# A change to a kernel

A Trainium2 kernel in Tile. Each change is traced through the code before it is run; then its result is given, and at the end why.

## The inputs

From the reference program:

~~~python
D_MODEL = 1024
BATCH = 1
SEQ = 2048
DEPTH = 1
CHUNK = 64
N_META = 16
Q_BLOCK = 128
D_MIX = D_MODEL
D_POOL = D_MIX // 2
POOL_WINDOWS = (2, 4, 8, 16)
N_POOL_GROUPS = len(POOL_WINDOWS)
POOL_GROUP = D_POOL // N_POOL_GROUPS
N_HEADS = 4
QK_NOPE = 128
QK_ROPE = 64
V_HEAD = 128
D_ATTN = N_HEADS * V_HEAD
Q_LORA = 256
KV_LORA = 128
ROPE_THETA = 10000.0
EPS = 1e-6
SPLIT_POINTS = (D_POOL, 2 * D_POOL, 2 * D_POOL + Q_LORA,
                2 * D_POOL + Q_LORA + KV_LORA,
                2 * D_POOL + Q_LORA + KV_LORA + QK_ROPE)
D_IN = 2 * D_POOL + Q_LORA + KV_LORA + QK_ROPE + D_ATTN
kernel_name = "hymba_pool_mla_hybrid"
_drawn_inputs = setup_inputs
def setup_inputs(seed: int = 0) -> dict:
    key = jax.random.key(seed)
    ks = jax.random.split(key, 16)
    f32 = jnp.float32
    def nrm(k, shape, scale):
        return jax.random.normal(k, shape, f32) * scale
    return {
        "x": nrm(ks[0], (BATCH, SEQ, D_MODEL), 1.0),
        "meta_tokens": nrm(ks[1], (N_META, D_MODEL), 1.0),
        "norm_g": 1.0 + nrm(ks[2], (DEPTH, D_MODEL), 0.02),
        "w_in": nrm(ks[3], (DEPTH, D_MODEL, D_IN), D_MODEL ** -0.5),
        "q_norm_g": 1.0 + nrm(ks[4], (DEPTH, Q_LORA), 0.02),
        "w_q_b": nrm(ks[5], (DEPTH, Q_LORA, N_HEADS * (QK_NOPE + QK_ROPE)), Q_LORA ** -0.5),
        "kv_norm_g": 1.0 + nrm(ks[6], (DEPTH, KV_LORA), 0.02),
        "w_kv_b": nrm(ks[7], (DEPTH, KV_LORA, N_HEADS * (QK_NOPE + V_HEAD)), KV_LORA ** -0.5),
        "pool_w": nrm(ks[8], (DEPTH, N_POOL_GROUPS, POOL_GROUP, POOL_GROUP), POOL_GROUP ** -0.5),
        "pool_scale": 1.0 + nrm(ks[9], (DEPTH, D_POOL), 0.02),
        "w_out": nrm(ks[10], (DEPTH, D_MIX, D_MODEL), D_MIX ** -0.5),
        "final_norm_g": 1.0 + nrm(ks[11], (D_MODEL,), 0.02),
    }
def setup_inputs(seed=0):
    import zlib
    import numpy as np
    out = dict(_drawn_inputs(seed))
    spreads = {}
    factors = {'meta_tokens': 5.875,
     'norm_g': 5.569,
     'q_norm_g': 8.0,
     'kv_norm_g': 8.0,
     'pool_scale': 8.0,
     'final_norm_g': 2.827}
    for name, (base, spread) in spreads.items():
        noise = np.random.default_rng([zlib.crc32(name.encode()), seed]).standard_normal(out[name].shape)
        drawn = base * np.exp(spread * noise) if base else spread * noise
        out[name] = __import__('jax').numpy.asarray(drawn.astype(out[name].dtype))
    for name, factor in factors.items():
        out[name] = (out[name] * factor).astype(out[name].dtype)
    return out
~~~

## The kernel

This version passes the check below. Parts that the changes do not touch are left out, as marked.

~~~python
from contextlib import ExitStack
import numpy as np
import concourse.bass as bass
import concourse.tile as tile
from concourse import mybir
from concourse.masks import make_identity
F32 = mybir.dt.float32
F32R = mybir.dt.float32r
F16 = mybir.dt.float16
I32 = mybir.dt.int32
AF = mybir.ActivationFunctionType
ALU = mybir.AluOpType
AX = mybir.AxisListType
P = 128
D = 1024
SEQ = 2048
META = 16
L = SEQ + META
H = 4
CH = 64
KT = D // P
NJ = (L + P - 1) // P
G = 256
NG = SEQ // G
EPS = 1e-6
ALPHA = float(192.0 ** -0.5)
WINDOWS = (2, 4, 8, 16)
SV = float(2.0 ** 8)
UNSCALE = float(2.0 ** -9)
LNP = float(14.0 * np.log(2.0))
LPOOL = (0, 1, 1, 1, 1)
KLO = 1024
PGT = 4
A_ROWS = (0, 0, 0, 1, 1, 1, 1, 1, 1, 1, 1, 1, 1)
A_LAG = 0
B1_LAG = 1
B2_LAG = 0
ATT1 = (2, 4, 2)
ATT2 = (4, 4, 7)
# ... lines 40 to 52 stand in the diff
PTM = 1
XLP = 5
LASTP = ((0, 512), (512, 256), (768, 256))
N_WARM = 18
UB = 2
RB = 1
# ... lines 59 to 68 stand in the diff
    for i in range(n):
        nc.tensor.matmul(ps[:, i * P:(i + 1) * P], lhsT=cols[:, i:i + 1].broadcast_to([P, P]), rhs=ident, start=True, stop=True)
    nc.vector.reduce_max(out=out, in_=ps[:, :n * P].rearrange("p (n q) -> p n q", n=n), axis=AX.X)
def power_scale(nc, mx, inv, sc, up):
    nc.vector.tensor_scalar(out=inv, in0=mx, scalar1=float(2.0 ** -60), scalar2=None, op0=ALU.max)
    iv, sv = inv.bitcast(I32), sc.bitcast(I32)
    nc.vector.tensor_scalar(out=iv, in0=iv, scalar1=0x7F800000, scalar2=None, op0=ALU.bitwise_and)
    nc.vector.tensor_scalar(out=sv, in0=iv, scalar1=-1.0, scalar2=float((254 + up) << 23), op0=ALU.mult, op1=ALU.add)
def hymba(tc, hT, hcat, tab, w_tok, w_m, w_out, wqT, wqr, wkT, wv, pool_w,
          gains, gkv, gfin, out):
# ... lines 79 to 81 left out
    def open_pool(name, bufs=1, side=None, space=None):
        kw = dict(name=name, bufs=bufs)
        if not space:
            kw["reuse_waits"] = "tile"
        if side:
            kw["side"] = side
        if space:
            kw["space"] = space
        cm = tc.tile_pool(**kw)
        return cm, cm.__enter__()
    def close_pool(cm):
        cm.__exit__(None, None, None)
    ps_cm, psp = open_pool("psp", space=PSUM)
    def bank(tag, name):
        return psp.tile([P, 512], F32, name=name, tag=tag, bufs=NS if tag == "s" else 8 - NS)
    dr_cm, drp = open_pool("drp", space=bass.MemoryType.DRAM)
    const_cm, cp = open_pool("const", side="left")
    zero = cp.tile([P, 256], F16, name="zero")
    nc.vector.memset(zero, 0.0)
    pz = bank("m", "pz")
    for i in range(N_WARM):
        nc.tensor.matmul(pz[:, :256], lhsT=zero[:, :P], rhs=zero, start=True, stop=True)
    ident = cp.tile([P, P], F32, name="ident")
    make_identity(nc, ident)
    expo = cp.tile([P, 2], F32, name="expo")
    nc.gpsimd.memset(expo, -0.5)
    inv2 = cp.tile([P, 2], F32, name="inv2")
    nc.gpsimd.memset(inv2[:, 0:1], 1.0 / 256.0)
    nc.gpsimd.memset(inv2[:, 1:2], 1.0 / 128.0)
    gains_t = cp.tile([P, KT + 2 + 1 + H], F32, name="gains_t")
    nc.scalar.dma_start(out=gains_t, in_=gains)
    gin_t, gq_t, gkv_t, psc_t = gains_t[:, 0:8], gains_t[:, 8:10], gains_t[:, 10:11], gains_t[:, 11:15]
    warm = cp.tile([P, 1], F32, name="warm")
    nc.scalar.activation(out=warm, in_=expo[:, 0:1], func=AF.Exp)
    psh_t = cp.tile([P, H], F32, name="psh_t")
    nc.vector.tensor_scalar(out=psh_t, in0=psc_t, scalar1=0.5, scalar2=None, op0=ALU.mult)
    rall = cp.tile([P, 18], F32, name="rall")
    nc.gpsimd.memset(rall, 1.0)
    gxs = cp.tile([P, KT], F32, name="gxs")
    ginv = cp.tile([P, 1], F32, name="ginv")
    wsc = cp.tile([P, 12], F32, name="wsc")
# ... lines 123 to 128 stand in the diff
    kx_cm, kx = open_pool("kx", side="right")
    khi = kx.tile([P, 2, 2, L - KLO], F32R, name="khi", tag="khi", bufs=1, padded_shape=[P, 2, 2, 1088])
    vh = kv.tile([P, NJ, P], F16, name="vh")
    vl = kv.tile([P, NJ, P], F16, name="vl")
    vc = kv.tile([P, NJ - 1, P], F16, name="vc")
    nc.gpsimd.memset(vc, 0.0)
    weh = kv.tile([P, 2, H, P], F32R, name="weh")
    wel = kv.tile([P, 2, H, P], F32R, name="wel")
    wrh = kv.tile([P, 2, G], F32R, name="wrh")
    wrl = kv.tile([P, 2, G], F32R, name="wrl")
# ... lines 139 to 142 left out
    q_cm, qp = open_pool("qp", side="left")
    att1_cm, att1 = open_pool("att1", side="left")
    a_cm, ap = open_pool("ph0", side="right")
    xb = {}
    def load_tile(j):
        c0 = j * P
        T = min(P, L - c0)
        raw = ap.tile([P, KT, P], F32, name=f"raw{j}", tag="raw", bufs=2)
        xb[j] = (T, raw)
        nc.sync.dma_start(out=raw[:, :, :T], in_=hT[:, :, c0:c0 + T])
    def load_rest(j):
        c0 = j * P
        T, raw = xb[j]
        xt = ap.tile([P, D], F32, name=f"xt{j}", tag="xt", bufs=2)
        nc.sync.dma_start(out=xt[:T], in_=hcat[c0:c0 + T, :])
        tb = ap.tile([P, 2, 64], F32, name=f"tb{j}", tag="tb", bufs=TBB)
        nc.sync.dma_start(out=tb[:T], in_=tab[c0:c0 + T].rearrange("t (a b) -> t a b", a=2))
        xb[j] = (T, raw, xt, tb)
    wth = ap.tile([P, KT, 448], F32R, name="wth")
    wtl = ap.tile([P, KT, 448], F32R, name="wtl")
    p0 = {}
    for j in range(4):
        p0[j] = (None, None, bank("s", f"tok{j}"))
        xb[j] = (P, None)
    for c in range(4):
        wpool, wtag, wbufs = ((ap, "xt", 2), (qp, "oh", 1), (ap, "xt", 2), (qp, "ol", 1))[c]
        wraw = wpool.tile([P, 2, 448], F32, name=f"wraw{c}", tag=wtag, bufs=wbufs, padded_shape=[P, 2, 512])
        xraw, xh0, xl0 = ((ap if c < 2 else qp).tile([P, 2, 512], d, name=f"{n}0_{c}", tag=t if c < 2 else t2, bufs=2)
                          for n, d, t, t2 in (("raw", F32, "raw", "qr"), ("xh", F32R, "xh", "qh"), ("xl", F32R, "xl", "ql")))
        for k0, k1 in ((0, 1), (1, 2)) if c == 0 else ((0, 2),):
            nc.sync.dma_start(out=wraw[:, k0:k1], in_=w_tok[:, 2 * c + k0:2 * c + k1])
            nc.sync.dma_start(out=xraw[:, k0:k1], in_=hT[:, 2 * c + k0:2 * c + k1, 0:512])
        for e in range(2):
            k = 2 * c + e
            nc.scalar.mul(out=wth[:, k], in_=wraw[:, e], mul=gin_t[:, k:k + 1])
            if k == 0:
                nc.vector.tensor_copy(out=xh0[:, e], in_=xraw[:, e])
            else:
                nc.scalar.copy(out=xh0[:, e], in_=xraw[:, e])
            nc.vector.scalar_tensor_tensor(out=wtl[:, k], in0=wraw[:, e], scalar=gin_t[:, k:k + 1],
                                           in1=f(wth[:, k]), op0=ALU.mult, op1=ALU.subtract)
            nc.vector.tensor_sub(out=xl0[:, e], in0=xraw[:, e], in1=f(xh0[:, e]))
            for i, j in [(i, j) for i in range(3) for j in range(4)] if k == 0 else [(i, j) for j in range(4) for i in range(3)]:
                js = slice(j * P, j * P + P)
                for a, w in (((xh0, wth), (xh0, wtl), (xl0, wth))[i],):
                    nc.tensor.matmul(p0[j][2][:, :448], lhsT=a[:, e, js], rhs=w[:, k], start=k + i == 0, stop=k == KT - 1 and i == 2)
# ... lines 189 to 199 left out
                cq[s] = cap.tile([P, 2, 512], F32, name=f"cq{s}", tag="ca", bufs=5)
# ... lines 201 to 203 left out
    def phase0(j):
        T, raw = xb[j]
        xh = ap.tile([P, KT, P], F32R, name=f"xh{j}", tag="xh", bufs=2)
        xl = ap.tile([P, KT, P], F32R, name=f"xl{j}", tag="xl", bufs=2)
        ps = bank("s", f"tok{j}")
        p0[j] = (xh, xl, ps)
        nc.scalar.copy(out=xh[:, :, :T], in_=raw[:, :, :T])
# ... lines 211 to 216 left out
    def post0(j):
        T, raw, xt, tb = xb.pop(j)
        ps = p0.pop(j)[2]
        r = rall[:T, j:j + 1]
        ss = ap.tile([P, 1], F32, name=f"ss{j}", tag="ss", bufs=3)
# ... lines 222 to 241 left out
        nc.scalar.mul(out=vh[:T, j], in_=u[:T, 256:384], mul=SV)
# ... lines 243 to 246 left out
        c0 = j * P
        for (s, r0, o2, n2) in cq_parts(c0, T):
            nc.vector.tensor_copy(out=cq[s][:, :, r0:r0 + n2], in_=pt[:, 0:2, o2:o2 + n2])
        for t, b0, b1 in ((klo, 0, KLO + META), (khi, KLO, L)):
# ... lines 251 to 259 left out
    def prep_attention():
# ... lines 261 to 270 left out
        nc.vector.tensor_scalar(out=gqa, in0=gq_t, scalar1=ALPHA, scalar2=None, op0=ALU.mult)
        nc.vector.tensor_scalar(out=gks, in0=gkv_t, scalar1=UNSCALE, scalar2=None, op0=ALU.mult)
        nc.vector.tensor_tensor(out=wk_r, in0=wk_r, in1=gk_bc.rearrange("p (o c) -> p o c", o=1).broadcast_to([P, H, P]), op=ALU.mult)
        for i in range(2):
            pw = bank("m", f"we{i}").rearrange("p (h c) -> p h c", h=H)
            for h in range(H):
                nc.tensor.matmul(pw[:, h], lhsT=wq_r[:, h, i * P:(i + 1) * P], rhs=wk_r[:, h], start=True, stop=True)
            nc.scalar.mul(out=weh[:, i], in_=pw, mul=gqa[:, i:i + 1])
            nc.vector.scalar_tensor_tensor(out=wel[:, i], in0=pw, scalar=gqa[:, i:i + 1], in1=f(weh[:, i]), op0=ALU.mult, op1=ALU.subtract)
            nc.scalar.mul(out=wrh[:, i], in_=wr_r[:, i], mul=gqa[:, i:i + 1])
            nc.vector.scalar_tensor_tensor(out=wrl[:, i], in0=wr_r[:, i], scalar=gqa[:, i:i + 1], in1=f(wrh[:, i]), op0=ALU.mult, op1=ALU.subtract)
        nc.scalar.mul(out=wvh, in_=wv_r, mul=gks[:, 0:1])
        nc.vector.scalar_tensor_tensor(out=wvl, in0=wv_r, scalar=gks[:, 0:1], in1=f(wvh), op0=ALU.mult, op1=ALU.subtract)
    qs = {}
    def qprep(g):
        c, o = cq[g // 2], (g % 2) * G
        ch = qp.tile([P, 2, G], F32R, name=f"ch{g}", tag="ch", bufs=1)
        cl = qp.tile([P, 2, G], F32R, name=f"cl{g}", tag="cl", bufs=1)
        nc.scalar.copy(out=ch, in_=c[:, :, o:o + G])
        nc.vector.tensor_sub(out=cl, in0=c[:, :, o:o + G], in1=f(ch))
# ... lines 291 to 293 left out
        for hp in range(2):
            ps = bank(QB, f"qa{g}_{hp}").rearrange("p (h c t) -> p h c t", h=2, c=4)
# ... lines 296 to 303 left out
            nc.scalar.copy(out=dst, in_=ps)
            nc.vector.tensor_sub(out=ql[:, :, 2 * hp:2 * hp + 2].rearrange("p c h t -> p h c t"), in0=ps, in1=f(dst))
        tb = qp.tile([P, 2, 2, 64], F32, name=f"qtb{g}", tag="qtb", bufs=1)
        nc.sync.dma_start(out=tb, in_=tab[META + g * G:META + (g + 1) * G].rearrange("(s t) (a b) -> t s a b", s=2, a=2))
        ps = bank(QB, f"qp{g}")
# ... lines 309 to 314 left out
        p5 = ps.rearrange("p (s h d) -> p s h d", s=2, h=H)
        ra = qp.tile([P, 2, H, 64], F32, name=f"qra{g}", tag="ch", bufs=1)
        rb = qp.tile([P, 2, H, 64], F32, name=f"qrb{g}", tag="cl", bufs=1)
        for s in range(2):
            p4, cos, sin = p5[:, s], tb[:, s, 0:1], tb[:, s, 1:2]
            nc.vector.tensor_tensor(out=ra[:, s], in0=p4, in1=cos.broadcast_to([P, H, 64]), op=ALU.mult)
            nc.vector.tensor_tensor(out=rb[:, s, :, 0:32], in0=p4[:, :, 32:64], in1=sin[:, :, 0:32].broadcast_to([P, H, 32]), op=ALU.mult)
            nc.vector.tensor_tensor(out=rb[:, s, :, 32:64], in0=p4[:, :, 0:32], in1=sin[:, :, 32:64].broadcast_to([P, H, 32]), op=ALU.mult)
            nc.gpsimd.tensor_tensor(out=ra[:, s], in0=ra[:, s], in1=rb[:, s], op=ALU.add)
        pt = bank(QB, f"qt{g}").rearrange("p (s j c t) -> p s j c t", s=2, j=2, c=2)
        for s in range(2):
            for j in range(2):
                nc.tensor.transpose(out=pt[:, s, j].rearrange("p c t -> p (c t)"), in_=ra[:, s, 2 * j:2 * j + 2].rearrange("p a b -> p (a b)"), identity=ident)
        for s in range(2):
            for e in range(2):
                dst = qr[:, 2 * s:2 * s + 2, e::2].rearrange("p c h t -> p h c t")
                src = pt[e * 64:(e + 1) * 64, s]
                nc.scalar.copy(out=dst[0:64], in_=src)
# ... lines 333 to 338 stand in the diff
        rs = rsum.pop(g)[0]
        ri = qp.tile([P, 8], F32, name=f"ri{g}", tag="ri", bufs=2)
        nc.vector.reciprocal(out=ri, in_=rs.rearrange("p c a -> p (c a)"))
        ps = bank("m", f"rt{g}")
        nc.tensor.transpose(out=ps[:8, :P], in_=ri, identity=ident)
        rt = qp.tile([8, P], F32, name=f"rt{g}", tag="rt", bufs=1)
        nc.scalar.copy(out=rt, in_=ps[:8, :P])
        rd_ = drp.tile([8, 2, CH], F32, name=f"rd{g}")
        nc.scalar.dma_start(out=rd_.rearrange("a h t -> a (h t)"), in_=rt)
        rbs[g] = rd_
    ring = {}
    def set_pages(*sets):
        for n, tag in enumerate(("p", "hl", "pt")):
            ring[tag] = [[(pool, cnts[n]) for pool, cnts in sets for _ in range(cnts[n])], 0]
    def page(tag, shape, dt, name):
# ... lines 354 to 357 left out
        return pool.tile(shape, dt, name=name, tag=tag, bufs=b, padded_shape=full)
    def scores(c, p):
        qh, ql, qr = qs[c // 4]
        cc = c % 4
        n = META + CH * (c + 1)
        pages, nb = [], 0
        for t, b0, b1 in ((klo, 0, n),) if n <= KLO + META else ((klo, 0, KLO), (khi, KLO, n)):
            nt = (b1 - b0 + P - 1) // P
            npg = (nt + PGT - 1) // PGT
            ends = [nt * (i + 1) // npg * P for i in range(npg)]
            for e0, e1 in zip([0] + ends[:-1], ends):
                e1 = min(e1, b1 - b0)
# ... lines 370 to 372 left out
                pages.append((b0 + e0, m, [(o, min(per, m - o), t, e0 + o, nb + i) for i, o in enumerate(range(0, m, per))]))
                nb += nk
        st = qp.tile([P, 16], F32, name=f"st{c}_{p}", tag="st", bufs=6)
        mx, sm = st[:, 0:nb], st[:, 5:5 + nb]
# ... lines 377 to 384 left out
        for _, _, blocks in pages:
            for o, w, kt, ko, bi in blocks:
                ps = bank("s", f"s{c}_{p}_{bi}")
                sl = slice(ko, ko + w)
                nc.tensor.matmul(ps[:, :w], lhsT=q(qh), rhs=kt[:, 0, 0, sl], start=True, stop=False)
                nc.tensor.matmul(ps[:, :w], lhsT=q(qh), rhs=kt[:, 1, 0, sl], start=False, stop=False)
                nc.tensor.matmul(ps[:, :w], lhsT=q(ql), rhs=kt[:, 0, 0, sl], start=False, stop=False)
                nc.tensor.matmul(ps[:, :w], lhsT=q(qr), rhs=kt[:, 0, 1, sl], start=False, stop=False)
                nc.tensor.matmul(ps[:, :w], lhsT=q(qr), rhs=kt[:, 1, 1, sl], start=False, stop=True)
                if nb > 1:
                    nc.vector.reduce_max(out=mx[:, bi:bi + 1], in_=ps[:, :w], axis=AX.X)
                else:
                    nc.vector.reduce_max(out=nm, in_=ps[:, :w], axis=AX.X, negate=True)
                pss.append(ps)
        if nb > 1:
            nc.vector.reduce_max(out=nm, in_=mx, axis=AX.X, negate=True)
        nc.vector.tensor_scalar(out=nb_, in0=nm, scalar1=LNP, scalar2=None, op0=ALU.add)
        for pg, (base, m, blocks) in enumerate(pages):
            tail = META if m % P == META else 0
            mf = m - tail
            ntp = (mf + P - 1) // P
            cols = 2 * ntp * P + (P if tail else 0)
            pr = page("p", [P, m], F32, f"p{c}_{p}_{pg}")
            hf = page("hl", [P, cols], F16, f"hl{c}_{p}_{pg}")
            hl = hf[:, :2 * ntp * P].rearrange("p (a n) -> p a n", a=2)
            sp = hf[:, 2 * ntp * P:].rearrange("p (a n) -> p a n", a=4)
            if tail:
                nc.gpsimd.memset(sp, 0.0)
            elif ntp * P > m:
                nc.gpsimd.memset(hl[:, :, m:], 0.0)
            for o, w, _, _, bi in blocks:
                nc.scalar.activation(out=pr[:, o:o + w], in_=pss[bi][:, :w], func=AF.Exp, bias=nb_,
                                     accum_out=sm[:, bi:bi + 1] if nb > 1 else tot)
                sl = slice(o, min(o + w, mf))
                nc.scalar.copy(out=hl[:, 0, sl], in_=pr[:, sl])
                eng = nc.gpsimd if LPOOL[bi] else nc.vector
                eng.tensor_tensor(out=hl[:, 1, sl], in0=pr[:, sl], in1=hl[:, 0, sl], op=ALU.subtract)
            if tail:
                pe = pr[:, mf:m].rearrange("p (o n) -> p o n", o=1)
                nc.scalar.copy(out=sp[:, 0:2, :tail], in_=pe.broadcast_to([P, 2, tail]))
# ... lines 425 to 431 stand in the diff
        if rsum[g][1] == 8:
            recips(g)
    og = {}
    attn = {}
    def pv(c):
        g = c // 4
        if g not in og:
            og[g] = [qp.tile([P, H, 4, CH], F32R, name=f"oh{g}", tag="oh", bufs=1),
                     qp.tile([P, H, 4, CH], F32R, name=f"ol{g}", tag="ol", bufs=1), 0]
        oh, ol, _ = og[g]
        ps = bank("m", f"o{c}")
        pgs = pts.pop(c)
        ops = []
        for t0, nt, tail, pt in pgs:
            ops += [(v[:, t0 + t], pt[:, :, a + t]) for t in range(nt) for (v, a) in ((vh, 0), (vh, nt), (vl, 0))]
            if tail:
                ops.append((vc[:, t0 + nt - 1], pt[:, :, 2 * nt]))
        for i, (v, x) in enumerate(ops):
            nc.tensor.matmul(ps[:, :2 * P], lhsT=v, rhs=x, start=i == 0, stop=i == len(ops) - 1)
        src = ps[:, :2 * P].rearrange("p (h t) -> p h t", h=H)
        nc.scalar.copy(out=oh[:, :, c % 4], in_=src)
# ... lines 453 to 457 left out
    def vproj(g):
        oh, ol, _ = og.pop(g)
        pool = cab[0] if g >= 5 else cap
        t = pool.tile([P, H, G], F32, name=f"at{g}", tag="ca", bufs=3 if g >= 5 else 5)
        rd_ = rbs.pop(g).rearrange("(c a) h t -> a h c t", a=2)
        rb = [qp.tile([P, 2, 4, CH], F32, name=f"rb{g}_{p}", tag=("ch", "cl")[p], bufs=1) for p in range(2)]
        for p in range(2):
            for h in range(2):
                nc.scalar.dma_start(out=rb[p][:, h], in_=rd_[p, h].partition_broadcast(P))
        for hp in range(2):
            ps = bank("m", f"av{g}_{hp}")
            for h2 in range(2):
                h = 2 * hp + h2
                for i, (w, x) in enumerate(((wvh, oh), (wvl, oh), (wvh, ol))):
                    nc.tensor.matmul(ps[:, h2 * G:(h2 + 1) * G], lhsT=w[:, h], rhs=x[:, h].rearrange("p c t -> p (c t)"), start=i == 0, stop=i == 2)
            nc.vector.tensor_tensor(out=t[:, 2 * hp:2 * hp + 2].rearrange("p h t -> p (h t)"), in0=ps,
                                    in1=rb[hp].rearrange("p h c t -> p (h c t)"), op=ALU.mult)
        attn[g] = t
    pend = []
    def step(c, p, lag):
        scores(c, p)
        if p == 1:
            pend.append(c)
            while len(pend) > lag:
                pv(pend.pop(0))
    def flush():
        while pend:
# ... lines 485 to 558 stand in the diff
        for k in range(KT):
            for (a, x) in ((wh, xh), (wl, xh), (wh, xl)):
                nc.tensor.matmul(ps[:, :n - sk], lhsT=a[:, k], rhs=x[:, k, sk:n], start=e == 0, stop=e == 3 * KT - 1)
                e += 1
        return ps
    def pool_in(g, i, ps):
        n = SUBS[i][1]
# ... lines 566 to 572 stand in the diff
            lo += stp
            dst = c1.tile([P, 16 + n], F32, name=f"w{i}_{g}_{q}", tag="win", bufs=2, padded_shape=[P, 288])
            nc.vector.tensor_add(out=dst[:, lo:16 + n], in0=src[:, lo:16 + n], in1=src[:, lo - stp:16 + n - stp])
            src = dst
            stp *= 2
        t0 = 16 + n - G
        pl = c1.tile([P, G], F32, name=f"pl{i}_{g}", tag="th", bufs=2)
        nc.vector.scalar_tensor_tensor(out=pl, in0=src[:, t0:16 + n], scalar=1.0 / WINDOWS[g], in1=u[:, t0:16 + n],
                                       op0=ALU.mult, op1=ALU.subtract)
        plh = c1.tile([P, G], F32R, name=f"plh{i}_{g}", tag="plh", bufs=2)
        pll = c1.tile([P, G], F32R, name=f"pll{i}_{g}", tag="pll", bufs=1)
        nc.scalar.copy(out=plh, in_=pl)
        nc.vector.tensor_sub(out=pll, in0=pl, in1=f(plh))
        return plh, pll
# ... lines 587 to 597 stand in the diff
        pwh, pwl = cw["pw"]
        ps = bank("m", f"pm{i}_{g}")
        for e, (w, x) in enumerate(((pwh, plh), (pwl, plh), (pwh, pll))):
# ... lines 601 to 618 stand in the diff
        pw4 = pw_r.rearrange("p (g d) -> p g d", g=H)
# ... lines 620 to 676 stand in the diff
    posted = 0
    for j in range(4, NJ):
        load_tile(j)
        phase0(j)
        for i in range(posted, posted + POSTS.get(j, 1)):
            post0(i)
            load_rest(i + 2)
            posted += 1
# ... lines 685 to 697 left out
        for _ in range(per_tile.get(j, 0)):
            step(*rows.pop(0), A_LAG)
    gmx = qp.tile([P, 4], F32, name="gmx", tag="ri", bufs=2, padded_shape=[P, 8])
    nc.vector.tensor_reduce(out=gmx[:, 0:1], in_=gin_t, axis=AX.X, op=ALU.max, apply_absolute_value=True)
    spread_max(nc, bank("m", "gmx"), gmx, 1, ident, gmx[:, 1:2])
    power_scale(nc, gmx[:, 1:2], gmx[:, 2:3], gmx[:, 3:4], XSC)
    nc.vector.tensor_scalar(out=ginv, in0=gmx[:, 2:3], scalar1=float(2.0 ** -XSC), scalar2=None, op0=ALU.mult)
    nc.vector.tensor_scalar(out=gxs, in0=gin_t, scalar1=gmx[:, 3:4], scalar2=None, op0=ALU.mult)
    rt = qp.tile([18, P], F32, name="rt", tag="rt", bufs=1)
    prt = bank("m", "prt")
    nc.tensor.transpose(out=prt[:18, :P], in_=rall, identity=ident)
    nc.scalar.copy(out=rt, in_=prt[:18, :P])
    rd = drp.tile([18 * P], F32, name="rd")
    nc.scalar.dma_start(out=rd.rearrange("(a b) -> a b", b=P), in_=rt)
    close_pool(a_cm)
    cb_cm, cbp = open_pool("cab", side="right")
    cab.append(cbp)
    att3_cm, att3 = open_pool("att3", side="left")
    att2_cm, att2 = open_pool("att2", side="right")
    set_pages((att1, ATT1), (att2, ATT2), (att3, ATT3))
    while rows:
# ... lines 719 to 725 stand in the diff
        for p in range(2):
            step(c, p, B1_LAG if not c1 else B2_LAG)
        if c == CLOSE:
            flush()
# ... lines 730 to 794 stand in the diff
    close_pool(mx_cm)
    close_pool(ca_cm)
    close_pool(const_cm)
    close_pool(dr_cm)
    close_pool(ps_cm)
def rope_constants():
    a = np.arange(32, dtype=np.float32) / np.float32(32)
    inv = np.float32(1.0) / (10000.0 ** a.astype(np.float64)).astype(np.float32)
    ang = (np.arange(L, dtype=np.float32)[:, None] * inv[None, :]).astype(np.float64)
    c, s = np.cos(ang).astype(np.float32), np.sin(ang).astype(np.float32)
    return np.ascontiguousarray(np.concatenate([c, c, -s, s], axis=1))
def layout(x, meta_tokens, norm_g, w_in, q_norm_g, w_q_b, kv_norm_g, w_kv_b,
           pool_w, pool_scale, w_out, final_norm_g):
    A = lambda v: np.ascontiguousarray(np.asarray(v))
    x, meta_tokens = A(x), A(meta_tokens)
    hcat = A(np.concatenate([meta_tokens, x[0]], axis=0))
# ... lines 811 to 813 left out
    wm = np.concatenate([w_in[:, :1024], w_in[:, 1472:1984]], axis=1)
    return {
        "hT": A(hcat.T.reshape(KT, P, L).transpose(1, 0, 2)),
        "hcat": hcat,
        "tab": rope_constants(),
        "w_tok": A(w_in[:, 1024:1472].reshape(KT, P, 448).transpose(1, 0, 2)),
        "w_m": A(wm.reshape(KT, P, 12, P).transpose(2, 1, 0, 3).reshape(12, P, D)),
        "w_out": A(A(w_out)[0].reshape(KT, P, D).transpose(1, 0, 2)),
# ... lines 822 to 826 left out
        "gains": A(np.concatenate([A(norm_g)[0].reshape(KT, P).T, A(q_norm_g)[0].reshape(2, P).T,
                                   A(kv_norm_g)[0].reshape(1, P).T, A(pool_scale)[0].reshape(H, P).T], axis=1)),
        "gkv": A(A(kv_norm_g)[0]),
        "gfin": A(final_norm_g),
    }
def kernel(x, meta_tokens, norm_g, w_in, q_norm_g, w_q_b, kv_norm_g, w_kv_b,
           pool_w, pool_scale, w_out, final_norm_g):
    import concourse.bacc as bacc
    from concourse.bass_utils import run_bass_kernel_spmd
    arrays = layout(x, meta_tokens, norm_g, w_in, q_norm_g, w_q_b, kv_norm_g, w_kv_b,
                    pool_w, pool_scale, w_out, final_norm_g)
# ... lines 838 to 840 left out
    out = nc.dram_tensor("out_dram", (SEQ, D), F32, kind="ExternalOutput").ap()
# ... lines 842 to 844 left out
    return r.results[0]["out_dram"].reshape(1, SEQ, D)
~~~

## The check

Each version is built for the chip and then run in the instruction-level simulator with its race detector on. The run must end, and the outputs must be finite and agree with the reference within bounds. A version can fail by a data race, a semaphore race, a deadlock, NaN or inf, wrong values, a read of memory that it has not written, or a refusal by the build. The simulator fills memory that was never written with NaN and refuses most reads of bytes that still belong to an earlier tile. Tile gives a tile its slot at its first write; tiles of one tag take their slots in the order in which the code first writes them, while other ready work may be reordered; a deadlock over slots is found when the kernel is built. The race detector takes semaphore waits and drains, with what follows from them, as order. Queue order serves between TensorE's matmuls and transposes, except in the row-tile case below; on another engine it does not order a compute instruction's write after an earlier compute instruction's read, whatever the distance. It also counts as data races, when nothing orders them, two engines on one PSUM bank and 32-partition quadrant, reads included; two matmuls from different row tiles of one tiling mode into one bank and quadrant; and two Pool instructions in which different Q7 cores both read or both write the same 16 partitions, the cores being counted from each operand's start partition. A wait on an engine's compute instruction covers its earlier compute instructions. Most reads of SBUF or PSUM bytes last written under another tensor's name are refused, padding included.

## Change 1, to the kernel above

~~~diff
--- before.py
+++ after.py
@@ -40,13 +40,11 @@
 ATT3 = (1, 1, 1)
 NS = 6
 QB = "m"
-FILL = {9: 1, 8: 1, 12: 1, 13: 2, 10: 1}
-WPIECE = 512
+FILL = {13: 1, 12: 1, 11: 1, 10: 1, 9: 1, 8: 1}
 XSC = 9
 WSC = 14
 ORDER = (5, 6, 7, 4)
 QG0 = 14
-WRB = 2
 TBB = 2
 VCB = 8
 VCE = 'ppv'
@@ -59,10 +57,12 @@
 Q0_AT = 6
 Q1_AT = 7
 POSTS = {4: 1, 5: 2, 6: 2}
-XPRE = (1, 2)
 QAT = {22: 6, 26: 7, 30: 4, 19: 3, 15: 2}
 CLOSE = 17
-C1_AT = 15
+TAIL = """a3 b3 a4 03 13 b4 a5 04 b5 o0 05 o1 x2 14 o2 15 o3 x3 20 o4 21 o5 o6 22 o7 g 23 p0 24 25 q0 x4
+          p1 30 q1 p2 31 q2 32 p3 33 q3 34 35 p4 x5 40 q4 41 p5 42 q5 43 p6 44 q6 45 p7 x6 50 q7 51 p8 52 q8 53 p9 54 q9 55
+          p10 x7 60 q10 61 p11 62 q11 63 64 65 70 71 72 p12 73 q12 p13 74 75 q13 p14 q14 p15 q15"""
+PREP = {17: 'a0', 16: 'b0 x0', 15: 'a1', 14: 'b1 a2', 13: 'b2', 12: 'x1'}
 def f(ap):
     return ap.bitcast(F32)
 def spread_max(nc, ps, cols, n, ident, out):
@@ -123,6 +123,7 @@
     winv = cp.tile([P, 12], F32, name="winv")
     whalf = cp.tile([P, 12], F32, name="whalf")
     psi = cp.tile([P, H], F32, name="psi")
+    wmx = cp.tile([P, 12], F32, name="wmx")
     ca_cm, cap = open_pool("ca", side="left")
     kv_cm, kv = open_pool("kv", side="left")
     klo = kv.tile([P, 2, 2, KLO + META], F32R, name="klo")
@@ -333,6 +334,7 @@
                 nc.vector.tensor_sub(out=dst[64:128], in0=src, in1=f(dst[0:64]))
         qs[g] = (qh, ql, qr)
     pts = {}
+    last_tr = [None]
     rsum = {}
     rbs = {}
     def recips(g):
@@ -425,7 +427,7 @@
                 nc.vector.tensor_sub(out=sp[:, 2, :tail], in0=pr[:, mf:m], in1=sp[:, 0, :tail])
             if p == 0:
                 pts.setdefault(c, []).append((base // P, ntp, tail, page("pt", [P, 2, cols // P, P], F16, f"pt{c}_{pg}")))
-            nc.sync.dma_start_transpose(out=pts[c][pg][3][:, p], in_=hf)
+            last_tr[0] = nc.sync.dma_start_transpose(out=pts[c][pg][3][:, p], in_=hf).ins
         if nb > 1:
             nc.vector.reduce_sum(out=tot, in_=sm, axis=AX.X)
         rsum[g][1] += 1
@@ -485,74 +487,64 @@
             pv(pend.pop(0))
     SUBS = [(0, 272)] + [(272 + 256 * i, 256) for i in range(7)]
     MORDER = (0, 4, 1, 5, 2, 6, 3, 7, 8, 9, 10, 11)
-    PASSES = ((0, 1), (2, 3, 4, 5, 6, 7))
     cpools = []
-    cnt = {"wr": 0, "wh": 0, "wl": 0}
-    xs, xpairs, wts, mixg = {}, {}, {}, {}
-    def wtile(tag, cols, dt, name):
-        n = cnt[tag]
-        cnt[tag] += 1
-        b = WRB if tag == "wr" else 2
-        pool = cpools[0 if len(cpools) == 1 or n % 4 < b else 1]
-        b = (WRB if pool is cpools[0] else 4 - WRB) if tag == "wr" else 2
-        return pool.tile([P, cols], dt, name=name, tag=tag, bufs=b, padded_shape=[P, 1088 if tag == "wr" else D])
-    def big(slot, name, dt, n):
-        if slot == 0:
-            t = kx.tile([P, n], dt, name=name, tag="khi", bufs=1, padded_shape=[P, 4352 * (2 if dt == F16 else 1)])
-        else:
-            pool = cpools[0] if slot == 1 else cpools[1]
-            t = pool.tile([P, n], dt, name=name, tag=f"y{slot}", bufs=1, padded_shape=[P, 4096 * (2 if dt == F16 else 1)])
-        return t
+    cnt = [0]
+    xs, wts, wos, mixg = {}, {}, {}, {}
+    cw = {}
+    def raw(cols, name):
+        n = cnt[0]
+        cnt[0] += 1
+        pool, b = (cpools[0], 2) if len(cpools) == 1 or n % 3 < 2 else (cpools[1], 1)
+        return pool.tile([P, cols], F32, name=name, tag="wr", bufs=b, padded_shape=[P, 1088])
     def load_x(i):
         o, n = SUBS[i]
-        if i // 2 not in xpairs:
-            xpairs[i // 2] = big(i // 2, f"x{i // 2}", F16, 2 * KT * (SUBS[i][1] + SUBS[i + 1][1]))
-        at = 0 if i % 2 == 0 else 2 * KT * SUBS[i - 1][1]
-        xp = xpairs[i // 2][:, at:at + 2 * KT * n].rearrange("p (a k t) -> p a k t", a=2, k=KT)
-        xh, xl = xp[:, 0], xp[:, 1]
-        rbc = cw["pool"].tile([P, n], F32, name=f"rbc{i}", tag="rbc", bufs=2, padded_shape=[P, 272])
+        if "x" not in cw:
+            cw["x"] = kx.tile([P, 2, 4352], F16, name="xx", tag="khi", bufs=1, padded_shape=[P, 2, 4352])
+        x = cw["x"][:, i % 2, :2 * KT * n].rearrange("p (a k t) -> p a k t", a=2, k=KT)
+        xh, xl = x[:, 0], x[:, 1]
+        rbc = cw["pool"].tile([P, n], F32, name=f"rbc{i}", tag="rbc", bufs=1, padded_shape=[P, 272])
         nc.scalar.dma_start(out=rbc, in_=rd[o:o + n].partition_broadcast(P))
         for k0 in (0, 4):
-            raw = wtile("wr", 4 * n, F32, f"yr{i}_{k0}").rearrange("p (k t) -> p k t", k=4)
-            nc.sync.dma_start(out=raw, in_=hT[:, k0:k0 + 4, o:o + n])
+            xr = raw(4 * n, f"yr{i}_{k0}").rearrange("p (k t) -> p k t", k=4)
+            nc.sync.dma_start(out=xr, in_=hT[:, k0:k0 + 4, o:o + n])
             for k in range(k0, k0 + 4):
-                nc.vector.scalar_tensor_tensor(out=raw[:, k - k0], in0=raw[:, k - k0], scalar=gxs[:, k:k + 1], in1=rbc,
+                nc.vector.scalar_tensor_tensor(out=xr[:, k - k0], in0=xr[:, k - k0], scalar=gxs[:, k:k + 1], in1=rbc,
                                                op0=ALU.mult, op1=ALU.mult)
             for k in (k0, k0 + 2):
-                nc.scalar.copy(out=xh[:, k:k + 2], in_=raw[:, k - k0:k - k0 + 2])
-                nc.gpsimd.tensor_tensor(out=xl[:, k:k + 2], in0=raw[:, k - k0:k - k0 + 2], in1=xh[:, k:k + 2], op=ALU.subtract)
+                nc.scalar.copy(out=xh[:, k:k + 2], in_=xr[:, k - k0:k - k0 + 2])
+                nc.gpsimd.tensor_tensor(out=xl[:, k:k + 2], in0=xr[:, k - k0:k - k0 + 2], in1=xh[:, k:k + 2], op=ALU.subtract)
         xs[i] = (xh, xl)
-    def load_w(ps_, *ms):
-        wrs = []
-        for m in ms:
-            wr = wtile("wr", D, F32, f"wr{ps_}_{m}")
+    def load_w(pi):
+        for e in range(2):
+            m = MORDER[2 * pi + e]
+            wr = raw(D, f"wr{m}")
             nc.sync.dma_start(out=wr, in_=w_m[m])
-            wrs.append(wr)
-        if ps_ == 0:
-            mx = cw["pool"].tile([P, 4], F32, name=f"wmx{ms[0]}", tag="wmx", bufs=2)
-            for e, wr in enumerate(wrs):
-                nc.vector.tensor_reduce(out=mx[:, e:e + 1], in_=wr, axis=AX.X, op=ALU.max, apply_absolute_value=True)
-            spread_max(nc, bank("m", f"wmx{ms[0]}"), mx, 2, ident, mx[:, 2:4])
-            for e, m in enumerate(ms):
-                c = slice(m, m + 1)
-                power_scale(nc, mx[:, 2 + e:3 + e], winv[:, c], wsc[:, c], WSC)
-                nc.vector.tensor_scalar(out=winv[:, c], in0=winv[:, c], scalar1=ginv, scalar2=float(2.0 ** -WSC), op0=ALU.mult, op1=ALU.mult)
-                nc.vector.tensor_scalar(out=whalf[:, c], in0=winv[:, c], scalar1=0.5, scalar2=None, op0=ALU.mult)
-                if 4 <= m < 8:
-                    nc.vector.tensor_tensor(out=psi[:, m - 4:m - 3], in0=psh_t[:, m - 4:m - 3], in1=winv[:, c], op=ALU.mult)
-        for m, wr in zip(ms, wrs):
-            wh = wtile("wh", D, F16, f"wh{ps_}_{m}")
-            wl = wtile("wl", D, F16, f"wl{ps_}_{m}")
-            sc = wsc[:, m:m + 1]
-            for o in range(0, D, WPIECE):
-                sl = slice(o, o + WPIECE)
-                nc.scalar.mul(out=wh[:, sl], in_=wr[:, sl], mul=sc)
-                nc.vector.scalar_tensor_tensor(out=wl[:, sl], in0=wr[:, sl], scalar=sc, in1=wh[:, sl], op0=ALU.mult, op1=ALU.subtract)
-            wts[(ps_, m)] = (wh.rearrange("p (k c) -> p k c", k=KT), wl.rearrange("p (k c) -> p k c", k=KT))
-    def mproj(ps_, m, i):
+            wp = cpools[0 if pi < 3 else 1].tile([P, 2, D], F16, name=f"w{m}")
+            nc.scalar.activation(out=wp[:, 1], in_=wr, func=AF.Abs, accum_out=wmx[:, 2 * pi + e:2 * pi + e + 1])
+            wts[m] = (wr, wp, 2 * pi + e)
+    def scale_w(pi):
+        sl = slice(2 * pi, 2 * pi + 2)
+        spread_max(nc, bank("m", f"wmx{pi}"), wmx[:, sl], 2, ident, wsc[:, sl])
+        power_scale(nc, wsc[:, sl], winv[:, sl], wsc[:, sl], WSC)
+        nc.vector.tensor_scalar(out=winv[:, sl], in0=winv[:, sl], scalar1=ginv, scalar2=float(2.0 ** -WSC), op0=ALU.mult, op1=ALU.mult)
+        nc.vector.tensor_scalar(out=whalf[:, sl], in0=winv[:, sl], scalar1=0.5, scalar2=None, op0=ALU.mult)
+        if pi < 4:
+            nc.vector.tensor_tensor(out=psi[:, pi:pi + 1], in0=psh_t[:, pi:pi + 1], in1=winv[:, 2 * pi + 1:2 * pi + 2], op=ALU.mult)
+        for e in range(2):
+            m = MORDER[2 * pi + e]
+            wr, wp, at = wts[m]
+            sc = wsc[:, at:at + 1]
+            a, b = slice(0, 512), slice(512, 1024)
+            nc.scalar.mul(out=wp[:, 0, a], in_=wr[:, a], mul=sc)
+            nc.vector.scalar_tensor_tensor(out=wp[:, 1, a], in0=wr[:, a], scalar=sc, in1=wp[:, 0, a], op0=ALU.mult, op1=ALU.subtract)
+            nc.scalar.mul(out=wr[:, b], in_=wr[:, b], mul=sc)
+            nc.scalar.copy(out=wp[:, 0, b], in_=wr[:, b])
+            nc.gpsimd.tensor_tensor(out=wp[:, 1, b], in0=wr[:, b], in1=wp[:, 0, b], op=ALU.subtract)
+            wts[m] = (wp[:, 0].rearrange("p (k c) -> p k c", k=KT), wp[:, 1].rearrange("p (k c) -> p k c", k=KT), at)
+    def mproj(m, i):
         o, n = SUBS[i]
         sk = n - G if m >= 4 else 0
-        wh, wl = wts[(ps_, m)]
+        wh, wl, _ = wts[m]
         xh, xl = xs[i]
         ps = bank("s", f"mp{i}_{m}")
         e = 0
@@ -566,7 +558,7 @@
         c1, carry = cw["pool"], cw["carry"]
         u = c1.tile([P, 16 + n], F32, name=f"u{i}_{g}", tag="u", bufs=2, padded_shape=[P, 288])
         nc.gpsimd.tensor_copy(out=u[:, 0:16], in_=carry[:, g])
-        nc.scalar.mul(out=u[:, 16:16 + n], in_=ps[:, :n], mul=winv[:, g:g + 1])
+        nc.scalar.mul(out=u[:, 16:16 + n], in_=ps[:, :n], mul=winv[:, 2 * g:2 * g + 1])
         nc.gpsimd.tensor_copy(out=carry[:, g], in_=u[:, n:n + 16])
         src, lo, stp = u, 0, 1
         for q in range(g + 1):
@@ -587,11 +579,11 @@
     def gate(m, i, ps):
         gt = cw["pool"].tile([P, G], F32, name=f"gt{i}_{m}", tag="gt", bufs=3)
         th = cw["pool"].tile([P, G], F32, name=f"th{i}_{m}", tag="th", bufs=2)
-        nc.scalar.activation(out=th, in_=ps[:, :G], func=AF.Tanh, scale=whalf[:, m:m + 1])
+        nc.scalar.activation(out=th, in_=ps[:, :G], func=AF.Tanh, scale=whalf[:, wts[m][2]:wts[m][2] + 1])
         if m < 8:
             nc.vector.scalar_tensor_tensor(out=gt, in0=th, scalar=1.0, in1=ps[:, :G], op0=ALU.add, op1=ALU.mult)
         else:
-            nc.scalar.mul(out=gt, in_=ps[:, :G], mul=winv[:, m:m + 1])
+            nc.scalar.mul(out=gt, in_=ps[:, :G], mul=winv[:, wts[m][2]:wts[m][2] + 1])
             nc.vector.scalar_tensor_tensor(out=gt, in0=th, scalar=1.0, in1=gt, op0=ALU.add, op1=ALU.mult)
         return gt
     def pool_out(g, i, plh, pll, gt):
@@ -601,18 +593,14 @@
             nc.tensor.matmul(ps[:, :G], lhsT=w[:, g], rhs=x, start=e == 0, stop=e == 2)
         nc.vector.scalar_tensor_tensor(out=mixg[i][:, g], in0=ps[:, :G], scalar=psi[:, g:g + 1],
                                        in1=gt, op0=ALU.mult, op1=ALU.mult)
-    cw = {}
     def pre_c(pool):
         cpools.append(pool)
         cw["pool"] = pool
         cw["carry"] = pool.tile([P, H, 16], F32, name="carry")
         nc.gpsimd.memset(cw["carry"], 0.0)
-        for i in PASSES[0]:
-            mixg[i] = pool.tile([P, H, G], F32, name=f"mix{i}")
-        load_x(0)
-        load_w(0, *MORDER[0:2])
-        load_x(1)
-        pw_r = wtile("wr", H * P, F32, "pw_r")
+    def load_pw():
+        pool = cw["pool"]
+        pw_r = raw(H * P, "pw_r")
         nc.sync.dma_start(out=pw_r, in_=pool_w)
         pwh = pool.tile([P, H, P], F32R, name="pwh")
         pwl = pool.tile([P, H, P], F32R, name="pwl")
@@ -620,57 +608,80 @@
         nc.scalar.copy(out=pwh, in_=pw4)
         nc.vector.tensor_sub(out=pwl, in0=pw4, in1=f(pwh))
         cw["pw"] = (pwh, pwl)
-    wos = {}
-    WOSLOT = (0, 4, 1, 2)
-    def load_wo(kp):
-        t = big(WOSLOT[kp], f"wo{kp}", F32R, 4096).rearrange("p (a e n) -> p a e n", a=2, e=2)
-        for e in range(2):
-            k = 2 * kp + e
-            wr = wtile("wr", D, F32, f"wor{k}")
-            nc.sync.dma_start(out=wr, in_=w_out[:, k])
-            nc.scalar.copy(out=t[:, 0, e], in_=wr)
-            nc.vector.tensor_sub(out=t[:, 1, e], in0=wr, in1=f(t[:, 0, e]))
-            wos[k] = (t[:, 0, e], t[:, 1, e])
+    def load_wo(k):
+        t = cpools[1].tile([P, 2, D], F32R, name=f"wo{k}")
+        wr = raw(D, f"wor{k}")
+        nc.sync.dma_start(out=wr, in_=w_out[:, k])
+        nc.scalar.copy(out=t[:, 0], in_=wr)
+        nc.vector.tensor_sub(out=t[:, 1], in0=wr, in1=f(t[:, 0]))
+        wos[k] = (t[:, 0], t[:, 1])
     delayed = []
-    def run_pass(ps_):
-        subs = PASSES[ps_]
-        for pi in range(0, len(MORDER), 2):
-            m0, m1 = MORDER[pi], MORDER[pi + 1]
-            for n, i in enumerate(subs):
-                if i not in xs:
-                    load_x(i)
-                if (ps_, m0) not in wts:
-                    load_w(ps_, m0, m1)
-                if n == len(subs) // 2 and pi + 2 < len(MORDER):
-                    load_w(ps_, MORDER[pi + 2], MORDER[pi + 3])
-                q0 = mproj(ps_, m0, i)
-                if m0 < 4:
-                    pls = pool_in(m0, i, q0)
-                else:
-                    g0 = gate(m0, i, q0)
-                g1 = gate(m1, i, mproj(ps_, m1, i))
-                while delayed:
-                    pool_out(*delayed.pop())
-                if m0 < 4:
-                    delayed.append((m0, i, *pls, g1))
-                else:
-                    t = attn[i]
-                    for m, gt in ((m0, g0), (m1, g1)):
-                        nc.gpsimd.tensor_tensor(out=t[:, m - 8], in0=t[:, m - 8], in1=gt, op=ALU.mult)
-                if ps_ == 0 and pi == 2 * XPRE[n]:
-                    load_x(2 + n)
-                if ps_ == 0 and pi == len(MORDER) - 2 and n == 0:
-                    load_w(1, *MORDER[0:2])
-                if ps_ == 1:
-                    if pi == 0 and n < 4:
-                        if n + 4 not in xs:
-                            load_x(n + 4)
-                    if n == 3 and pi in (4, 6):
-                        load_wo(pi // 2 - 2)
-                    if pi == len(MORDER) - 2 and n in (1, 3):
-                        load_wo(2 + n // 2)
-            del wts[(ps_, m0)], wts[(ps_, m1)]
-            yield
+    def pair(i, pi):
+        m0, m1 = MORDER[2 * pi], MORDER[2 * pi + 1]
+        if i not in mixg:
+            mixg[i] = cpools[i % 3 // 2].tile([P, H, G], F32, name=f"mix{i}", tag="mix", bufs=1 if i % 3 == 2 else 2)
+        q0 = mproj(m0, i)
+        if m0 < 4:
+            pls = pool_in(m0, i, q0)
+        else:
+            g0 = gate(m0, i, q0)
+        g1 = gate(m1, i, mproj(m1, i))
+        while delayed:
+            pool_out(*delayed.pop())
+        if m0 < 4:
+            delayed.append((m0, i, *pls, g1))
+        else:
+            t = attn[i]
+            for m, gt in ((m0, g0), (m1, g1)):
+                nc.gpsimd.tensor_tensor(out=t[:, m - 8], in0=t[:, m - 8], in1=gt, op=ALU.mult)
+    mhl = {}
+    def op_prep(t):
+        mh = cpools[1].tile([P, KT, P], F32R, name=f"mh{t}", tag="mh", bufs=2)
+        if t % 2 == 0:
+            ml = cpools[1].tile([P, KT, P], F32R, name=f"ml{t}", tag="ml", bufs=1)
+        else:
+            if "ml" not in cw:
+                cw["ml"] = cap.tile([P, KT, P], F32R, name="ml_odd", tag="ca", bufs=5)
+            ml = cw["ml"]
+        a = attn[t // 2][:, :, (t % 2) * P:(t % 2 + 1) * P]
+        m = mixg[t // 2][:, :, (t % 2) * P:(t % 2 + 1) * P]
+        nc.scalar.copy(out=mh[:, 0:4], in_=m)
+        nc.scalar.copy(out=mh[:, 4:8], in_=a)
+        nc.gpsimd.tensor_tensor(out=ml[:, 0:4], in0=m, in1=f(mh[:, 0:4]), op=ALU.subtract)
+        nc.vector.tensor_sub(out=ml[:, 4:8], in0=a, in1=f(mh[:, 4:8]))
+        xr = raw(D, f"xr{t}")
+        nc.sync.dma_start(out=xr, in_=hcat[META + t * P:META + (t + 1) * P, :])
+        mhl[t] = (mh, ml, xr)
+    def op(t):
+        mh, ml, xr = mhl.pop(t)
+        gf = cw["gf"]
+        ss = cpools[1].tile([P, 6], F32, name=f"oss{t}", tag="oss", bufs=3)
+        pieces = ((0, 512), (512, 512)) if t < SEQ // P - 1 else LASTP
+        for hf, (c0, w) in enumerate(pieces):
+            ps = bank("s", f"op{t}_{hf}")
+            sl = slice(c0, c0 + w)
+            i = 0
+            for k in range(KT):
+                wh, wl = wos[k]
+                for (x, y) in ((mh, wh), (mh, wl), (ml, wh)):
+                    nc.tensor.matmul(ps[:, :w], lhsT=x[:, k], rhs=y[:, sl], start=i == 0, stop=i == 3 * KT - 1)
+                    i += 1
+            nc.vector.tensor_add(out=xr[:, sl], in0=ps[:, :w], in1=xr[:, sl])
+            sq = cpools[1].tile([P, 512], F16, name=f"osq{t}_{hf}", tag="osq", bufs=1)
+            nc.scalar.activation(out=sq[:, :w], in_=xr[:, sl], func=AF.Square, scale=1.0 / 32.0, accum_out=ss[:, hf:hf + 1])
+        nc.vector.reduce_sum(out=ss[:, 4:5], in_=ss[:, 0:len(pieces)], axis=AX.X)
+        nc.gpsimd.tensor_scalar(out=ss[:, 4:5], in0=ss[:, 4:5], scalar1=EPS, scalar2=None, op0=ALU.add)
+        nc.gpsimd.tensor_tensor(out=ss[:, 5:6], in0=ss[:, 4:5], in1=expo[:, 0:1], op=ALU.pow)
+        if t < SEQ // P - 1:
+            nc.vector.scalar_tensor_tensor(out=xr, in0=xr, scalar=ss[:, 5:6], in1=gf, op0=ALU.mult, op1=ALU.mult)
+            nc.sync.dma_start(out=out[t * P:(t + 1) * P, :], in_=xr)
+        else:
+            nc.vector.tensor_tensor(out=xr[:, 512:], in0=xr[:, 512:], in1=gf[:, 512:], op=ALU.mult)
+            nc.vector.scalar_tensor_tensor(out=xr[:, :512], in0=xr[:, :512], scalar=ss[:, 5:6], in1=gf[:, :512],
+                                           op0=ALU.mult, op1=ALU.mult)
+            nc.sync.dma_start(out=out[t * P:(t + 1) * P, :512], in_=xr[:, :512])
+            nc.scalar.mul(out=xr[:, 512:], in_=xr[:, 512:], mul=ss[:, 5:6])
+            nc.scalar.dma_start(out=out[t * P:(t + 1) * P, 512:], in_=xr[:, 512:])
     set_pages((att1, ATT1))
     rows = [(c, p) for c in range(8) for p in range(2)]
     per_tile = {j: v for j, v in zip(range(4, 17), A_ROWS)}
@@ -719,7 +730,7 @@
         step(*rows.pop(0), A_LAG)
     seq = [c for g in ORDER + (3, 2) for c in range(4 * g + 3, 4 * g - 1, -1)]
     c1 = None
-    fill = run_pass(0)
+    fill = [(0, 0), (0, 1), (0, 2), (1, 0), (1, 1), (1, 2)]
     for c in seq:
         if c in QAT:
             qprep(QAT[c])
@@ -730,65 +741,32 @@
             close_pool(att2_cm)
             set_pages((att1, ATT1), (att3, ATT3))
             c1_cm, c1 = open_pool("c1", side="right")
-        if c == C1_AT:
             pre_c(c1)
+        for u in PREP.get(c, "").split():
+            {"a": load_w, "b": scale_w, "x": load_x}[u[0]](int(u[1]))
+            if u == "b0":
+                load_pw()
         for _ in range(FILL.get(c, 0)):
-            next(fill)
+            pair(*fill.pop(0))
     flush()
     close_pool(att3_cm)
     close_pool(att1_cm)
     close_pool(q_cm)
     close_pool(kv_cm)
     mx_cm, mxp = open_pool("mixp", side="left")
-    for i in range(2, NG):
-        mixg[i] = mxp.tile([P, H, G], F32, name=f"mix{i}")
-    c2_cm, c2 = open_pool("c2", side="right")
-    cpools += [c2, mxp]
-    for _ in fill:
-        pass
-    gf = mxp.tile([P, D], F32, name="gf", tag="gf", bufs=1)
-    nc.scalar.dma_start(out=gf, in_=gfin.partition_broadcast(P))
-    for _ in run_pass(1):
-        pass
-    for t in range(SEQ // P):
-        xr = wtile("wr", D, F32, f"xr{t}")
-        nc.sync.dma_start(out=xr, in_=hcat[META + t * P:META + (t + 1) * P, :])
-        mh = c2.tile([P, D], F32R, name=f"mh{t}", tag="mh", bufs=2).rearrange("p (k t) -> p k t", k=KT)
-        ml = c2.tile([P, D], F32R, name=f"ml{t}", tag="ml", bufs=2).rearrange("p (k t) -> p k t", k=KT)
-        a = attn[t // 2][:, :, (t % 2) * P:(t % 2 + 1) * P]
-        m = mixg[t // 2][:, :, (t % 2) * P:(t % 2 + 1) * P]
-        nc.scalar.copy(out=mh[:, 0:4], in_=m)
-        nc.scalar.copy(out=mh[:, 4:8], in_=a)
-        nc.gpsimd.tensor_tensor(out=ml[:, 0:4], in0=m, in1=f(mh[:, 0:4]), op=ALU.subtract)
-        nc.vector.tensor_sub(out=ml[:, 4:8], in0=a, in1=f(mh[:, 4:8]))
-        ss = c2.tile([P, 6], F32, name=f"oss{t}", tag="oss", bufs=3)
-        pieces = ((0, 512), (512, 512)) if t < SEQ // P - 1 else LASTP
-        for hf, (c0, w) in enumerate(pieces):
-            ps = bank("s", f"op{t}_{hf}")
-            sl = slice(c0, c0 + w)
-            i = 0
-            for k in range(KT):
-                wh, wl = wos[k]
-                for (x, y) in ((mh, wh), (mh, wl), (ml, wh)):
-                    nc.tensor.matmul(ps[:, :w], lhsT=x[:, k], rhs=y[:, sl], start=i == 0, stop=i == 3 * KT - 1)
-                    i += 1
-            nc.vector.tensor_add(out=xr[:, sl], in0=ps[:, :w], in1=xr[:, sl])
-            sq = mxp.tile([P, 512], F32, name=f"osq{t}_{hf}", tag="osq", bufs=1)
-            nc.scalar.activation(out=sq[:, :w], in_=xr[:, sl], func=AF.Square, scale=1.0 / 32.0, accum_out=ss[:, hf:hf + 1])
-        nc.vector.reduce_sum(out=ss[:, 4:5], in_=ss[:, 0:len(pieces)], axis=AX.X)
-        nc.gpsimd.tensor_scalar(out=ss[:, 4:5], in0=ss[:, 4:5], scalar1=EPS, scalar2=None, op0=ALU.add)
-        nc.gpsimd.tensor_tensor(out=ss[:, 5:6], in0=ss[:, 4:5], in1=expo[:, 0:1], op=ALU.pow)
-        if t < SEQ // P - 1:
-            nc.vector.scalar_tensor_tensor(out=xr, in0=xr, scalar=ss[:, 5:6], in1=gf, op0=ALU.mult, op1=ALU.mult)
-            nc.sync.dma_start(out=out[t * P:(t + 1) * P, :], in_=xr)
+    cpools.append(mxp)
+    while fill:
+        pair(*fill.pop(0))
+    for u in TAIL.split():
+        if u[0] == "g":
+            cw["gf"] = mxp.tile([P, D], F32, name="gf")
+            nc.scalar.dma_start(out=cw["gf"], in_=gfin.partition_broadcast(P))
+        elif u[0] in "pq":
+            {"p": op_prep, "q": op}[u[0]](int(u[1:]))
+        elif u[0] in "abxo":
+            {"a": load_w, "b": scale_w, "x": load_x, "o": load_wo}[u[0]](int(u[1:]))
         else:
-            nc.vector.tensor_tensor(out=xr[:, 512:], in0=xr[:, 512:], in1=gf[:, 512:], op=ALU.mult)
-            nc.vector.scalar_tensor_tensor(out=xr[:, :512], in0=xr[:, :512], scalar=ss[:, 5:6], in1=gf[:, :512],
-                                           op0=ALU.mult, op1=ALU.mult)
-            nc.sync.dma_start(out=out[t * P:(t + 1) * P, :512], in_=xr[:, :512])
-            nc.scalar.mul(out=xr[:, 512:], in_=xr[:, 512:], mul=ss[:, 5:6])
-            nc.scalar.dma_start(out=out[t * P:(t + 1) * P, 512:], in_=xr[:, 512:])
-    close_pool(c2_cm)
+            pair(int(u[0]), int(u[1]))
     close_pool(c1_cm)
     close_pool(cb_cm)
     close_pool(kx_cm)
~~~

### Trace

1. Hunks in order.
 - Constants: `FILL` changes, `WPIECE`/`WRB` go, and `TAIL` and `PREP` strings set the schedule.
 - `wmx` [P,12] joins the const pool.
 - `last_tr` stores the transpose instruction.
 - `raw` replaces `wtile`: tag "wr", two slots in c1, one in mixp.
 - `load_x`: one F16 tile `xx` under tag "khi", halves chosen by `i % 2`; `rbc` has one slot.
 - `load_w`/`scale_w`: weights are kept once as `wp` tiles; the scale comes from an Abs sum.
 - Columns of `winv`/`whalf` are now indexed by position in `MORDER`.
 - `pre_c` is split and `load_pw` is new. `load_wo` makes one 8 KiB tile per k.
 - `pair` allocates tag "mix" tiles.
 - `op_prep`/`op` split the output loop; odd `ml` comes from `cap`, tag "ca".
 - The c2 pool goes; mixp is `cpools[1]`.

2. `last_tr`: only the assignment shows in the printed lines, and the transpose DMA is the same one on the sync queue. It closes here.

3. Column indexing. `MORDER` = 0,4,1,5,2,6,3,7,8,... Block g<4 sits at column 2g, as `winv[:, 2 * g:2 * g + 1]` reads. Block 4+pi sits at 2pi+1, as the `psi` line reads. The gates read `wts[m][2]`, the stored `at`. All of them match.

4. Does the Abs sum give a bad scale? The sum over 1024 weights of spread 1/32 is about 25, so the power is 16. `sc` is near 2^14/16 = 1024, up to the factor 2 or so in `power_scale`. A weight of 0.03 becomes about 30, well inside F16, and the low part near 0.01 stays normal. `winv` undoes the power. `spread_max` writes `wsc[:, sl]`; `power_scale` reads it as `mx` into `winv` first and then overwrites `wsc`. Values hold up.

5. Raw slots. With only c1 (two slots):
 - a0 takes n=0,1, and b0 then reads them last; `load_pw` takes 2.
 - x0 takes 3,4; a1 takes 5,6, released by b1; a2 takes 7,8, released by b2; x1 takes 9,10.

 In `TAIL` a3 takes 11 (mixp) and 12; b3 follows. a4 takes 13 and 14, and b4 comes before a5. Later p4 holds one slot while x5 cycles through two and q4 follows. Up to three slots serve, and no raw tile waits for work behind a later raw tile.

6. `xx` takes the "khi" slot. `khi` is read only where n = 16 + 64(c+1) > 1040, so c ≥ 16. c=16 is the last such entry of `seq` (23..20, 31..28 and 27..24 by `ORDER`, 19..16, then 15..8). x0 runs under `PREP[16]`, after the `step(c, p, ...)` lines of c=16. The release is reachable. Halves are reused as x2 over x0 after pair 05, and Tile orders that.

7. Mix slots. mix0, mix1, mix3, mix4, mix6, mix7 share two c1 slots; mix2, mix5 share the mixp slot. mix3 is first written by the delayed `pool_out` in pair 31, after p1, the last reader of mix0. mix4 follows p3 ("p5" comes only later), mix5 follows p5, mix6 p7, mix7 p9. No cycle there.

8. Space, the final phase, in bytes.
 - mixp: wp 6×4096 = 24576, wr 4352, mix 4096, wo 65536, mh 8192, ml 4096, osq 1024, gf 4096, oss 96; 116064.
 - c1: wr 8704, wp 24576, mix 8192, carry 256, rbc 1088, u and win 4608, th 2048, plh 2048, pll 1024, gt 3072, pw 4096; 59712.
 - khi 17408, cab 12288, ca 20480. The sum is 225952, and about 1664 of const.

 The previous version by the same count has c1 60864, c2 82528, mixp 30720 and the same 50176, which is 224288 plus const. That already exceeds 208 KiB and passes, so the descriptor scratch is evidently not taken in full. The new total, about 227616, lies under 229376 (224 KiB). The true limit is not printed, so a refusal for space is possible but not shown.

9. Odd `ml`: `cw["ml"] = cap.tile([P, KT, P], F32R, name="ml_odd", tag="ca", bufs=5)`. Which tiles share that tag? `cq[s]` tiles, 512 columns each over 2048, so four: cq0..cq3. `vproj` adds `at{g}` from `cap` for g < 5: at0, at1, at4, at3, at2. That is nine tiles on five slots. First, cq0-3 and at0 fill all five. Then at1, at4, at3, at2 can take the four slots that the cq tiles give up after their last `qprep`. After `vproj(2)` all five slots hold at0..at4.

10. Can one of these be free when `ml_odd` is first written? Its first use is p1, that is `op_prep(1)`. `a = attn[t // 2][...]` with t=1 is the second half of attn[0], at0. The writes are
 `nc.gpsimd.tensor_tensor(out=ml[:, 0:4], in0=m, ...)` and
 `nc.vector.tensor_sub(out=ml[:, 4:8], in0=a, in1=f(mh[:, 4:8]))`.
 The second reads at0 and writes `ml_odd`. at0's release waits for all its accessors, this `tensor_sub` among them. The `tensor_sub` needs `ml_odd` to have a slot, and the slot needs a release in "ca".

11. Could another tile of the tag be released first? at1 is last read in p3, at2 in p5, at3 in p7, at4 in p9. Each of those is an odd `op_prep` whose `tensor_sub` writes the same `cw["ml"]` tile. So every one of the five holders has a reader that writes `ml_odd`. Reordering does not help: whichever write of `ml_odd` comes first, it needs the slot, and every holder's release lies behind a write to `ml_odd`. The cq tiles are already counted as released, and at5..at7 live in `cab`, another pool. The cycle stands on every schedule.

12. Even `ml` sits in mixp with its own one-slot tag: p2 reuses it after q0, so it is free of this. `rbc`, `osq` and the two `mh` slots are consumed in order by p/q pairs; q0 precedes p2. New operands: GpSimd touches only SBUF, and PSUM reads stay on VectorE and ScalarE. Nothing earlier breaks.

13. Weighing: the slot cycle on tag "ca" (five live `at` tiles, a sixth tile whose writer is the last reader of each) is certain and is met when the build allots slots. The narrow space total is the only thing that could come earlier, and its limit is unseen. The forecast is a deadlock found while building.

Verdict before the run: it deadlocks (chance of passing: 4 in 100).

### Result

The version deadlocked.

~~~text
DeadlockException: Deadlock detected!
Tile ml_odd_7448 (needed by I-7451, InstTensorTensor from kernel.py::650) is waiting for a slot of tag 'ca' of pool 'ca' (bufs=5); all of that tag's slots are held by at0_1543, at1_2021, at2_6254, at3_5561, at4_4885.
Tile rbc6_8736 (needed by I-8737, InstDMACopy from kernel.py::506) is waiting for a slot of tag 'rbc' of pool 'c1' (bufs=1); all of that tag's slots are held by rbc5_8085.
Tile yr5_0_8087 (needed by I-8088, InstDMACopy from kernel.py::509) is waiting for a slot of tag 'wr' of pool 'c1' (bufs=2); all of that tag's slots are held by xr2_7590, xr3_7807.
Tile xr4_8083 (needed by I-8084, InstDMACopy from kernel.py::653) is waiting for a slot of tag 'wr' of pool 'mixp' (bufs=1); all of that tag's slots are held by xr1_7453.
Tile mix3_7455 (needed by I-7664, InstTensorScalarPtr from kernel.py::594) is waiting for a slot of tag 'mix' of pool 'c1' (bufs=2); all of that tag's slots are held by mix0_5398, mix1_5932.
Tile mh4_8077 (needed by I-8079, InstTensorCopy from kernel.py::648) is waiting for a slot of tag 'mh' of pool 'mixp' (bufs=2); all of that tag's slots are held by mh1_7447, mh3_7802.
Tile pm3_2_7881 (needed by I-7882, InstMatmult from kernel.py::593) is waiting for a slot of tag 'm' of pool 'psp' (bufs=2); all of that tag's slots are held by pm3_0_7660, pm3_1_7797.
Tile u4_2_8341 (needed by I-8342, InstTensorCopy from kernel.py::560) is waiting for a slot of tag 'u' of pool 'c1' (bufs=2); all of that tag's slots are held by u4_0_8133, u4_1_8261.
Tile gt3_7_7877 (needed by I-7880, InstTensorScalarPtr from kernel.py::584) is waiting for a slot of tag 'gt' of pool 'c1' (bufs=3); all of that tag's slots are held by gt3_4_7518, gt3_5_7656, gt3_6_7793.
Tile pll3_3_7849 (needed by I-7851, InstTensorTensor from kernel.py::577) is waiting for a slot of tag 'pll' of pool 'c1' (bufs=1); all of that tag's slots are held by pll3_2_7765.
[cut]
~~~

## Trying a fix

Steps 9 to 11 of the trace found this. In the first line of the message `ml_odd` waits on tag `ca` with `bufs=5`, held by `at0` to `at4`, and I-7451 is the `InstTensorTensor` whose missing slot keeps `at0` from being released.

~~~diff
--- before.py
+++ after.py
@@ -638,5 +638,5 @@
     def op_prep(t):
         mh = cpools[1].tile([P, KT, P], F32R, name=f"mh{t}", tag="mh", bufs=2)
-        if t % 2 == 0:
+        if t % 2 == 0 or t < 3:
             ml = cpools[1].tile([P, KT, P], F32R, name=f"ml{t}", tag="ml", bufs=1)
         else:
~~~

`ml1` now uses mixp's one `ml` slot: q0 precedes p1, and q1 precedes p2. Thus p1 can finish with `at0`, whose slot `ml_odd` takes at p3. No bytes are added. Recounting `wr`, `mix`, `gt` and the halves of `xx` over `TAIL` shows no second cycle. The space total near 227616 bytes and values not yet tested remain the main risks. Chance of passing: 77 in 100.

The patched version passed the check.

The run confirms that the slot cycle is gone and that the patched version fits in space; it was not run on a chip. I-7451 (line 650) is the GpSimd subtract, which does not read `at0`; the `tensor_sub` after it does. The patch cures the fault. It gives up the separate slot for `ml1`, which now waits for q0. Keeping every `ml` in mixp's one slot is another untested mend.

## Why change 1 failed

The rule that decides the case is in the check: a tile gets its slot at its first write. That a slot is freed only after all accessors of its tile is Tile's own rule, and the message agrees with it. Before the change `ml` had its own tag in pool c2 with `bufs=2`, so tag "ca" served only the `cq` and `at` tiles.

On a chip. The build stops while the instructions are being ordered, so no program exists and nothing reaches a chip.

The trace in hindsight. Steps 9 to 11 decided it: they set the five holders against `bufs=5` and followed each to its last reader.

Step 6 lists "31..28 and 27..24 by `ORDER`", but `ORDER` is (5, 6, 7, 4), so 27..24 comes before 31..28. Its conclusion stands, because c=16 is still the last entry that reads `khi`.

Step 8 left the space limit open. The patched version has the same pool sizes and passes, so the space fits.

Step 9 takes the `cq` tiles from partly left-out lines; the message supports its end state.

Step 12 counts `rbc` among what the p/q pairs consume, but only `load_x` writes and reads it. Nothing in the verdict turns on this.

To carry over. When a change puts a tile into an existing pool tag, list every tile holding that tag at its first write. If they fill all the slots, check that at least one can be released without waiting for an instruction that accesses the new tile or that depends on such an instruction.
